# A change to a kernel

A Trainium2 kernel in raw Bass for eight cores. Each change is traced through the code before it is run; then its result is given, and at the end why.

## The inputs

From the reference program:

~~~python
D_MODEL = 1024
BATCH = 16
SEQ = 256
DEPTH = 1
DEC_BATCH = 8
DEC_SEQ = 1024
PAST_LEN = 512
GRID_W = 64
N_DIFF_HEADS = 6
DIFF_HEAD_DIM = 64
DIFF_V_DIM = 2 * DIFF_HEAD_DIM
N_FOURIER_HEADS = 4
FOURIER_HEAD_DIM = 64
D_FOURIER = N_FOURIER_HEADS * FOURIER_HEAD_DIM
D_ATTN = N_DIFF_HEADS * DIFF_V_DIM
D_MIX = D_FOURIER + D_ATTN
D_QK = N_DIFF_HEADS * 2 * DIFF_HEAD_DIM
D_IN = D_FOURIER + 2 * D_QK + D_ATTN
D_FF = 2816
CONV_W = 3
ROPE_THETA = 10000.0
EPS = 1e-6
Q_BLOCK = 128
def setup_inputs(seed: int = 0) -> dict:
    key = jax.random.key(seed)
    ks = jax.random.split(key, 26)
    f32 = jnp.float32
    def nrm(k, shape, s):
        return jax.random.normal(k, shape, f32) * s
    return {
        'x_prompt': nrm(ks[0], (BATCH, SEQ, D_MODEL), 1.0),
        'x_sample': nrm(ks[1], (DEC_BATCH, DEC_SEQ, D_MODEL), 1.0),
        'cache_k': nrm(ks[2], (DEC_BATCH, DEPTH, N_DIFF_HEADS, PAST_LEN, 2, DIFF_HEAD_DIM), 1.0),
        'cache_v': nrm(ks[3], (DEC_BATCH, DEPTH, N_DIFF_HEADS, PAST_LEN, DIFF_V_DIM), 1.0),
        'c': nrm(ks[4], (DEC_BATCH, D_MODEL), 1.0),
        'c_ctx': nrm(ks[5], (D_MODEL,), 1.0),
        'norm1_g': 1.0 + nrm(ks[6], (DEPTH, D_MODEL), 0.02),
        'norm2_g': 1.0 + nrm(ks[7], (DEPTH, D_MODEL), 0.02),
        'w_ada': nrm(ks[8], (DEPTH, D_MODEL, 6 * D_MODEL), 0.5 * D_MODEL ** -0.5),
        'b_ada': nrm(ks[9], (DEPTH, 6 * D_MODEL), 0.02),
        'w_in': nrm(ks[10], (DEPTH, D_MODEL, D_IN), D_MODEL ** -0.5),
        'q_norm_g': 1.0 + nrm(ks[11], (DEPTH, DIFF_HEAD_DIM), 0.02),
        'k_norm_g': 1.0 + nrm(ks[12], (DEPTH, DIFF_HEAD_DIM), 0.02),
        'lam_q1': nrm(ks[13], (DEPTH, DIFF_HEAD_DIM), 0.1),
        'lam_k1': nrm(ks[14], (DEPTH, DIFF_HEAD_DIM), 0.1),
        'lam_q2': nrm(ks[15], (DEPTH, DIFF_HEAD_DIM), 0.1),
        'lam_k2': nrm(ks[16], (DEPTH, DIFF_HEAD_DIM), 0.1),
        'subln_g': 1.0 + nrm(ks[17], (DEPTH, DIFF_V_DIM), 0.02),
        'w_out': nrm(ks[18], (DEPTH, D_MIX, D_MODEL), D_MIX ** -0.5),
        'w_gate': nrm(ks[19], (DEPTH, D_MODEL, D_FF), D_MODEL ** -0.5),
        'w_up': nrm(ks[20], (DEPTH, D_MODEL, D_FF), D_MODEL ** -0.5),
        'conv_w': nrm(ks[21], (DEPTH, CONV_W, D_FF), CONV_W ** -0.5),
        'conv_b': nrm(ks[22], (DEPTH, D_FF), 0.02),
        'w_down': nrm(ks[23], (DEPTH, D_FF, D_MODEL), D_FF ** -0.5),
    }
~~~

## The kernel

This version passes the check below. Parts that the changes do not touch are left out, as marked.

~~~python
import numpy as np
import ml_dtypes
import concourse.bass as bass
import concourse.mybir as mybir
from concourse.bass_utils import run_bass_kernel_spmd
from contextlib import ExitStack
F32 = mybir.dt.float32
BF16 = mybir.dt.bfloat16
AF = mybir.ActivationFunctionType
ALU = mybir.AluOpType
D = 1024
H = 6
DFF = 2816
NFC = DFF // 128
# ... lines 15 to 17 left out
NTOK = 1536
NV = 171
V_BADA, V_N1, V_N2, V_CS, V_CC, V_CW, V_CB, V_QG, V_KG, V_SG = 0, 48, 56, 64, 72, 80, 146, 168, 169, 170
def build_nc():
    nc = bass.Bass("TRN2", target_bir_lowering=False)
    def din(name, shape, dt=F32):
        return nc.dram_tensor(name, list(shape), dt, kind="ExternalInput").ap()
    def dout(name, shape, dt=F32):
        return nc.dram_tensor(name, list(shape), dt, kind="ExternalOutput").ap()
# ... lines 27 to 31 left out
    w_ada = din("w_ada", [24, 128, 8, 256])
# ... lines 33 to 46 left out
    with es:
# ... lines 48 to 52 left out
        def bank(i, n=512, off=0):
            return ps_all[:, i * 512 + off: i * 512 + off + n]
        vec = sb("vec", [128, NV])
        cbf = sb("cbf", [128, 4, 128], BF16)
        blk64, ones_bf, ident, perm = cbf[:, 0, :], cbf[:, 1, :], cbf[:, 2, :], cbf[:, 3, :]
        mods = sb("mods", [128, 6, 8, 2])
        G1 = sb("G1", [128, 8, 2])
        G2 = sb("G2", [128, 8, 2])
        sT = sb("sT", [128, 8, 2], BF16)
        lam_t = sb("lam_t", [128, 8])
        lamb = sb("lamb", [128, 256])
        epsc = sb("epsc", [128, 1])
        tmp16 = sb("tmp16", [128, 3, 16])
        dftc = sb("dftc", [128, 256], BF16)[:]
# ... lines 67 to 73 stand in the diff
            for s_ in shape[1:]:
                n *= s_
            if dt == F32:
                assert off + 4 * n <= ARENA_BYTES
                ap = arena[:, off // 4: off // 4 + n]
            else:
                assert off + 2 * n <= ARENA_BYTES
                ap = arena[:, off // 4: off // 4 + n // 2].bitcast(BF16)
            if len(shape) == 3:
                ap = ap.rearrange("p (a b) -> p a b", a=shape[1])
            elif len(shape) == 4:
                ap = ap.rearrange("p (a b c) -> p a b c", a=shape[1], b=shape[2])
            return ap
        x = [carve(b * 16384, [128, 8, 512]) for b in range(3)]
        hT = carve(49152, [128, 8, NTOK], BF16)
        mixT = hT
        wa0 = [carve(R0 + q * 4096, [128, 8, 256], BF16) for q in range(8)]
# ... lines 91 to 97 stand in the diff
        xfT = carve(R0 + 55584, [128, 2, NTOK], BF16)
        win_slots = [carve(R0 + 61728 + i * 8192, [128, 8, 512], BF16) for i in range(3)]
        sq_r = [carve(R0 + 86304 + i * 1024, [128, 512], BF16) for i in range(2)]
        qnb_r = [carve(R0 + 88352 + i * 1024, [128, 512], BF16) for i in range(2)]
        ln_r = [carve(R0 + 90400 + i * 2048, [128, 512]) for i in range(2)]
        qn_r = [carve(R0 + 94496 + i * 2048, [128, 512]) for i in range(2)]
        t1_r = [carve(R0 + 98592 + i * 2048, [128, 512]) for i in range(2)]
        ropeT = carve(R0 + 102688, [128, 2, 1024])
        cosT, sinT = ropeT[:, 0, :], ropeT[:, 1, :]
        vst_r = [carve(R0 + 113024 + i * 3072, [128, 768]) for i in range(2)]
        kst_r = [carve(R0 + 119168 + i * 2048, [128, 512]) for i in range(2)]
        kT_cache = carve(R0 + 123264, [128, 6, 512], BF16)
        V_cache = carve(R0 + 61728, [128, 4, 6, 130], BF16)
# ... lines 111 to 115 left out
        OS = [carve(oS + i * 4128, [128, 8, 129]) for i in range(2)]
# ... lines 117 to 128 left out
        rs = [carve(oS + i * 128 + 96, [128, 4]) for i in range(2)]
        tsc = [carve(oS + i * 128 + 112, [128, 4]) for i in range(2)]
# ... lines 131 to 142 stand in the diff
        wd = [carve(R0 + o_, [128, NFC, 128], BF16) for o_ in wd_off]
        neglam = lam_t[:, 5:6]
        sgs = lam_t[:, 6:7]
        d_vec, d_cbf, d_lamb = [sem("d_" + n) for n in ("vec", "cbf", "lamb")]
        d_x = [sem("d_x%d" % i) for i in range(3)]
        d_wa0 = [sem("d_wa0_%d" % i) for i in range(8)]
        d_wa1 = [sem("d_wa1_%d" % i) for i in range(4)]
        d_win = [sem("d_win%d" % i) for i in range(3)]
        d_rope, d_dftc, d_dftp, d_dfts, d_vc, d_wout, d_ck = [
            sem("d_" + n) for n in ("rope", "dftc", "dftp", "dfts", "vc", "wout", "ck")]
# ... lines 153 to 160 left out
        ada_mm = sem("ada_mm")
        ada_ev = sem("ada_ev")
        s_G = sem("s_G")
# ... lines 164 to 190 left out
        f2_mm = sem("f2_mm")
# ... lines 192 to 195 left out
        av_mm = sem("av_mm")
# ... lines 197 to 211 left out
        f_ok = sem("f_ok")
        op_mm = sem("op_mm")
        x1_ok = sem("x1_ok")
        sq2_ok = sem("sq2_ok")
        ss2_mm = sem("ss2_mm")
        ln2_ok = sem("ln2_ok")
        rs2_ok = sem("rs2_ok")
        xn2_ok = sem("xn2_ok")
        h2_d = sem("h2_d")
        h2_a = sem("h2_a")
        g_mm = sem("g_mm")
        u_mm = sem("u_mm")
# ... lines 224 to 229 left out
        order = [(m, b) for b in range(3) for m in range(4)] + [(m, b) for m in range(4, 14) for b in range(3)]
        order = [mb for mb in order if mb[0] < 2] + [mb for mb in order if mb[0] >= 2]
# ... lines 232 to 239 stand in the diff
        def rope_no(u):
            return sum(1 for x_ in range(6, u) if order[x_][1] < 2)
# ... lines 242 to 248 left out
        groups = []
        for hh in range(H):
            groups.append(("s", hh, 0))
            groups.append(("p", hh, 1024))
        for hh in range(H):
            groups.append(("s", hh, 512))
        NG = len(groups)
        aun = []
        for gi, (kind, hh, q0) in enumerate(groups):
# ... lines 258 to 260 left out
        NA = len(aun)
        pairs = [(0, 1), (2, 3)]
        av_at = []
        end_step = [0] * NG
        u_next = 0
        while u_next < NA:
            t = len(av_at)
            here = []
            while u_next < NA and u_next <= t - 2 and len(here) < (2 if t - u_next > 2 else 1):
                gi, ti, first, last = aun[u_next]
                if first and gi > 0 and t < end_step[gi - 1] + 2:
                    break
                if last:
                    end_step[gi] = t
                here.append(u_next)
                u_next += 1
# ... lines 277 to 288 stand in the diff
                return kT_own[:, hh, 1024 + 256 * p_ + ti * 128: 1024 + 256 * p_ + (ti + 1) * 128]
            if ti >= 8:
                return kT_cache[:, hh, (ti - 8) * 128:(ti - 7) * 128]
            return kT_own[:, hh, ti * 128:(ti + 1) * 128]
        def v_tile(g, ti, qb):
            kind, hh, q0 = groups[g]
            if kind == "p":
# ... lines 296 to 308 left out
        def pe_program(h):
            def ada_part(j, slots, landed, done, bk):
                for qq in range(4):
                    h.wait_ge(landed[qq], done)
                    for c2 in range(2):
                        c = 2 * qq + c2
                        for k in range(8):
                            ins = h.matmul(bank(bk, 2, 2 * c), slots[qq][:, k, c2 * 128:(c2 + 1) * 128], sT[:, k, :], start=(k == 0), stop=(k == 7))
                    ins.then_inc(ada_mm, 1)
            def sumsq1(b):
                h.wait_ge(sq1_ok, 2 * b + 2)
                for k in range(8):
                    ins = h.matmul(bank(b), ones_bf, sq1[:, k, :], start=(k == 0), stop=(k == 7))
                ins.then_inc(ss1_mm, 1)
# ... lines 323 to 329 left out
            for t in range(NU + 4):
# ... lines 331 to 348 left out
                step = units[t]
                if step[0] == "q":
                    m, b, u = step[1:]
# ... lines 352 to 360 left out
                        h.wait_ge(qn_ok, u - 8)
                    for k in range(8):
# ... lines 363 to 378 stand in the diff
                    h.wait_ge(v_eva, i - 1)
                    h.wait_ge(v_evd, i - 1)
                for k in range(8):
                    h.matmul(bank(B6, 256), hT[:, k, i * 128:(i + 1) * 128], win_slots[0][:, k, 256:512], start=(k == 0), stop=(k == 7))
                for k in range(8):
                    ins = h.matmul(bank(B7), hT[:, k, i * 128:(i + 1) * 128], win_slots[1][:, k, :], start=(k == 0), stop=(k == 7))
                ins.then_inc(v_mm, 1)
# ... lines 386 to 388 left out
            for i in range(12):
# ... lines 390 to 396 left out
                for fc in range(2):
                    ins = h.matmul(bank(i % 4, 256, fc * 256), xfT[:, fc, i * 128:(i + 1) * 128], dftc, start=True, stop=True)
                ins.then_inc(fu_mm, 1)
# ... lines 400 to 402 left out
            for n, (fc, tiles, table, ns, tok0, c0, ncol) in enumerate(f2):
# ... lines 404 to 410 left out
                for jl, j in enumerate(tiles):
                    for cs in range(2):
                        ins = h.matmul(bank(n % 4, ncol), u_tok[:, j, fc * 256 + cs * 128: fc * 256 + cs * 128 + 128],
# ... lines 414 to 423 stand in the diff
            def scores(t):
                g, ti, first, last = aun[t]
                kind, hh, q0 = groups[g]
# ... lines 427 to 429 left out
                halves = [(0, 0, 512)] if kind == "s" else [(0, 0, 256), (1, 256, 256)]
                for p_, c0, n in halves:
                    kt = k_tile(g, ti, p_)
                    q = qT[:, hh, q0 + c0:q0 + c0 + n]
                    h.matmul(bank(pr[0], n, c0), kt[0:64, :], q[0:64, :], start=True, stop=True)
                    ins = h.matmul(bank(pr[1], n, c0), kt[64:128, :], q[64:128, :], start=True, stop=True)
                ins.then_inc(qk_mm, 1)
            def weighted_values(u):
                g, ti, first, last = aun[u]
                E = E_r[u % NE]
                h.wait_ge(e_ok, u + 1)
                for r in range(8):
# ... lines 442 to 444 left out
                    ins = h.matmul(o_region(r), E[:, r // 4, qb * 128:(qb + 1) * 128], v_tile(g, ti, qb),
                                   start=first and r % 3 == 0, stop=last, skip_group_check=True)
                    if last and r in (2, 5):
                        ins.then_inc(o_mm, 1)
                ins.then_inc(av_mm, 1)
# ... lines 450 to 452 left out
            h.wait_ge(f2_eva, 4)
            h.wait_ge(f2_evd, 4)
# ... lines 455 to 496 stand in the diff
                        h.wait_ge(uT_ok, 3 * (f - 2) + b + 2)
                for k in range(8):
# ... lines 499 to 518 stand in the diff
                for b in range(3):
                    up_block(f, b)
            for j in range(24):
# ... lines 522 to 527 left out
                for f in range(NFC):
# ... lines 529 to 532 left out
                    ins = h.matmul(bank(down_bank(j)), wd[d_][:, f, :], uT[:, f, b * 512:(b + 1) * 512], start=(f == 0), stop=(f == NFC - 1))
                ins.then_inc(dn_mm, 1)
        def down_bank(j):
            return (6 * NFC + j) % 8
        def act_program(h):
            cond = vec[:, V_CS:V_CS + 16]
            h.wait_ge(d_vec, 16)
            h.activation(out=tmp16[:, 0, :], in_=cond, func=AF.Exp, scale=-1.0).then_inc(s_cexp, 1)
            h.wait_ge(s_eps, 1)
            def rstd_of(b):
                h.wait_ge(ss1_mm, b + 1)
                h.activation(out=rstd1[b], in_=bank(b), func=AF.Ln, scale=1.0 / D, bias=epsc[:]).then_inc(ln1_ok, 1)
                h.wait_ge(ln1_ok, b + 1)
                h.activation(out=rstd1[b], in_=rstd1[b], func=AF.Exp, scale=-0.5).then_inc(rs1_ok, 1)
            def h_odd(b):
                cnd = 0 if b < 2 else 1
                h.wait_ge(xn_ok, b + 1)
                if b == 0:
                    h.wait_ge(s_G, 1)
                    h.wait_ge(ada_ev, 2)
                for k in range(5, 8):
                    h.activation(out=hT[:, k, b * 512:(b + 1) * 512], in_=xn[b][:, k, :], func=AF.Identity,
                                 scale=G1[:, k, cnd:cnd + 1], bias=mods[:, 0, k, cnd:cnd + 1]).then_inc(h_a, 1)
# ... lines 556 to 566 left out
            for t in range(NU + 4):
                c_ = q_unit(t - 2)
                if c_ and c_[0] >= 2:
# ... lines 570 to 577 left out
                    h.activation(out=ln_r[r], in_=ln_r[r], func=AF.Exp, scale=-0.5).then_inc(rs_ok, 1)
                s_ = q_unit(t - 1)
                if s_:
# ... lines 581 to 584 left out
                    else:
# ... lines 586 to 588 left out
                        h.activation(out=sq_r[u % 2], in_=bank(u % 3), func=AF.Square).then_inc(sq_ok, 1)
# ... lines 590 to 613 left out
                h.activation(out=u_tok[:, i, :], in_=bank(i % 4), func=AF.Copy).then_inc(fu_eva, 1)
            for n, (fc, tiles, table, ns, tok0, c0, ncol) in enumerate(f2):
# ... lines 616 to 621 stand in the diff
                h.wait_ge(qk_mm, t + 1)
                if t >= NE:
                    h.wait_ge(av_mm, t - NE + 1)
                h.activation(out=E.rearrange("p c n -> p (c n)"), in_=ps_all[:, pr[0] * 512: pr[0] * 512 + 1024],
                             func=AF.Exp, scale=0.125).then_inc(e_ok, 1)
                for g in range(NG):
                    if ln_at[g] == t:
                        h.wait_ge(f_vv, g + 1)
# ... lines 630 to 659 stand in the diff
                w1 = vec[:, V_CW + 22 + f:V_CW + 22 + f + 1]
                cb = vec[:, V_CB + f:V_CB + f + 1]
                t1 = t1f[f % 2]
                g0 = ffn_bank(f, 0)
                h.wait_ge(g_mm, 3 * f + 2)
                if f >= 2:
                    h.wait_ge(uT_ok, 3 * (f - 1))
                h.activation(out=t1[:, 0:1024], in_=ps_all[:, g0 * 512:g0 * 512 + 1024], func=AF.Identity, scale=w1, bias=cb).then_inc(t1_a, 1)
                h.wait_ge(g_mm, 3 * f + 3)
                h.activation(out=t1[:, 1024:1536], in_=bank(ffn_bank(f, 2)), func=AF.Identity, scale=w1, bias=cb).then_inc(t1_a, 1)
                h.wait_ge(cv_ok, 4 * f + 4)
                h.activation(out=t1, in_=t1, func=AF.Silu).then_inc(si_ok, 1)
        def dve_program(h):
            cond = vec[:, V_CS:V_CS + 16]
            h.memset(epsc[:], EPS).then_inc(s_eps, 1)
            h.wait_ge(s_cexp, 1)
            h.tensor_scalar(out=tmp16[:, 1, :], in0=tmp16[:, 0, :], scalar1=1.0, scalar2=None, op0=ALU.add).then_inc(s_pre, 1)
# ... lines 677 to 679 left out
            h.tensor_tensor(out=sT[:].rearrange("p k c -> p c k"), in0=cond.rearrange("p (c k) -> p c k", c=2),
                            in1=tmp16[:, 2, :].rearrange("p (c k) -> p c k", c=2), op=ALU.mult).then_inc(s_pre, 1)
# ... lines 682 to 684 left out
            h.tensor_tensor(out=lamjunk[:].rearrange("p (a b) -> p a b", a=2), in0=lv[:, :, 0, :], in1=lv[:, :, 1, :], op=ALU.mult).then_inc(s_pre, 1)
            h.wait_ge(s_pre, 4)
            h.tensor_reduce(out=lam_t[:, 0:2], in_=lamjunk[:].rearrange("p (a b) -> p a b", a=2), axis=mybir.AxisListType.X, op=ALU.add).then_inc(s_pre, 1)
            h.wait_ge(s_cexp, 2)
            h.tensor_tensor(out=lam_t[:, 4:5], in0=lam_t[:, 2:3], in1=lam_t[:, 3:4], op=ALU.subtract).then_inc(s_pre, 1)
            h.wait_ge(s_pre, 6)
            h.tensor_scalar(out=lam_t[:, 5:6], in0=lam_t[:, 4:5], scalar1=LAM_INIT, scalar2=-1.0, op0=ALU.add, op1=ALU.mult).then_inc(s_pre, 1)
# ... lines 692 to 698 stand in the diff
                h.wait_ge(ada_ev, evicted)
                h.scalar_tensor_tensor(out=Gm[:], in0=mods[:, j, :, :], scalar=1.0, in1=vec[:, vcol:vcol + 8].unsqueeze(2).to_broadcast([128, 8, 2]),
                                       op0=ALU.add, op1=ALU.mult).then_inc(s_G, 1)
            def xn_of(b):
                h.wait_ge(rs1_ok, b + 1)
                h.tensor_tensor(out=xn[b], in0=x[b], in1=rstd1[b].unsqueeze(1).to_broadcast([128, 8, 512]), op=ALU.mult).then_inc(xn_ok, 1)
            def h_even(b):
                cnd = 0 if b < 2 else 1
                h.wait_ge(xn_ok, b + 1)
                for k in range(5):
                    h.tensor_scalar(out=hT[:, k, b * 512:(b + 1) * 512], in0=xn[b][:, k, :], scalar1=G1[:, k, cnd:cnd + 1],
                                    scalar2=mods[:, 0, k, cnd:cnd + 1], op0=ALU.mult, op1=ALU.add).then_inc(h_d, 1)
# ... lines 711 to 714 left out
            h.wait_ge(s_G, 1)
            h.wait_ge(ada_ev, 2)
# ... lines 717 to 722 left out
            for t in range(NU + 4):
                d = q_unit(t - 4)
                if d and d[0] >= 2 and d[1] < 2:
# ... lines 726 to 732 left out
                    h.tensor_tensor(out=qn_r[r], in0=bank(5), in1=sinT[:, b * 512:(b + 1) * 512], op=ALU.mult).then_inc(t2_ok, 1)
                    h.wait_ge(t2_ok, w + 1)
                    h.tensor_tensor(out=dst[:, hh, b * 512:(b + 1) * 512], in0=t1_r[r], in1=qn_r[r], op=ALU.add).then_inc(qk_ok, 1)
                c_ = q_unit(t - 2)
                if c_ and c_[0] >= 2:
                    m, b, u = c_
                    r = u % 2
                    gcol = vec[:, V_QG:V_QG + 1] if m < 8 else vec[:, V_KG:V_KG + 1]
                    h.wait_ge(rs_ok, u - 5)
                    if b == 2 and m < 8:
                        h.scalar_tensor_tensor(out=qT[:, m - 2, 1024:1536], in0=bank(u % 3), scalar=gcol, in1=ln_r[r], op0=ALU.mult, op1=ALU.mult).then_inc(qn_ok, 1)
                    elif b == 2:
# ... lines 745 to 747 left out
                        h.scalar_tensor_tensor(out=kst_r[m % 2], in0=bank(u % 3), scalar=gcol, in1=ln_r[r], op0=ALU.mult, op1=ALU.mult).then_inc(qn_ok, 1)
                    else:
                        w = rope_no(u)
                        if rope_before(u) > 0:
                            h.wait_ge(qk_ok, rope_before(u))
# ... lines 753 to 761 stand in the diff
                h.wait_ge(v_mm, i + 1)
                if i < 8:
                    h.tensor_copy(out=V_own[:, i, 2:6, 0:128], in_=bank(B7).rearrange("p (h d) -> p h d", d=128)).then_inc(v_evd, 1)
                else:
# ... lines 766 to 769 left out
                    h.wait_ge(v_evd, i + 1)
# ... lines 771 to 777 stand in the diff
            for n, (fc, tiles, table, ns, tok0, c0, ncol) in enumerate(f2):
# ... lines 779 to 785 stand in the diff
                of = o.rearrange("p r d -> p (r d)")
                h.wait_ge(o_mm, 2 * g + 1)
                h.tensor_copy(out=of[:, 0:387], in_=bank(4, 387)).then_inc(o_ev, 1)
                h.wait_ge(o_mm, 2 * g + 2)
                h.tensor_copy(out=of[:, 387:774], in_=bank(5, 387)).then_inc(o_ev, 1)
                h.wait_ge(av_mm, u_last + 1)
# ... lines 792 to 797 stand in the diff
                h.tensor_tensor(out=rsq[s_], in0=rz[s_][:, 0:4], in1=rz[s_][:, 0:4], op=ALU.mult).then_inc(f_rsq, 1)
                h.wait_ge(f_rho, g + 1)
# ... lines 800 to 805 stand in the diff
                h.tensor_reduce(out=ssq[s_], in_=wsq, axis=mybir.AxisListType.X, op=ALU.add).then_inc(f_ss, 1)
                h.wait_ge(f_ss, g + 1)
                h.wait_ge(f_rsq, g + 1)
                h.tensor_tensor(out=vv[s_], in0=ssq[s_], in1=rsq[s_], op=ALU.mult).then_inc(f_vv, 1)
            def scaled(g):
                s_ = g % 2
                h.wait_ge(f_rs, g + 1)
                h.tensor_tensor(out=tsc[s_], in0=rs[s_], in1=rz[s_][:, 0:4], op=ALU.mult).then_inc(f_t, 1)
                h.wait_ge(f_t, g + 1)
                h.tensor_tensor(out=on_r[s_], in0=w_r[s_], in1=tsc[s_].unsqueeze(2).to_broadcast([128, 4, 128]), op=ALU.mult).then_inc(f_on, 1)
            def to_mix(g):
# ... lines 817 to 852 stand in the diff
                w0 = vec[:, V_CW + f:V_CW + f + 1]
                w2 = vec[:, V_CW + 44 + f:V_CW + 44 + f + 1]
# ... lines 855 to 859 left out
                h.scalar_tensor_tensor(out=t1[:, 1:1024], in0=gs[:, 0:1023], scalar=w0, in1=t1[:, 1:1024], op0=ALU.mult, op1=ALU.add).then_inc(cv_ok, 1)
                h.scalar_tensor_tensor(out=taps(t1, 1, 256), in0=gp[:, :, 0:255], scalar=w0, in1=taps(t1, 1, 256), op0=ALU.mult, op1=ALU.add).then_inc(cv_ok, 1)
                h.wait_ge(cv_ok, 4 * f + 1)
                h.scalar_tensor_tensor(out=t1[:, 0:1023], in0=gs[:, 1:1024], scalar=w2, in1=t1[:, 0:1023], op0=ALU.mult, op1=ALU.add).then_inc(cv_ok, 1)
                h.wait_ge(cv_ok, 4 * f + 2)
                h.scalar_tensor_tensor(out=taps(t1, 0, 255), in0=gp[:, :, 1:256], scalar=w2, in1=taps(t1, 0, 255), op0=ALU.mult, op1=ALU.add).then_inc(cv_ok, 1)
                h.wait_ge(si_ok, f + 1)
                for b in range(3):
                    h.wait_ge(u_mm, 3 * f + b + 1)
                    h.tensor_tensor(out=uT[:, f, b * 512:(b + 1) * 512], in0=t1[:, b * 512:(b + 1) * 512], in1=bank(ffn_bank(f, 3 + b)), op=ALU.mult).then_inc(uT_ok, 1)
            for j in range(24):
                d_, b = j // 3, j % 3
                cnd = 0 if b < 2 else 1
                h.wait_ge(dn_mm, j + 1)
# ... lines 874 to 886 stand in the diff
                h.dma_start(out=win_slots[g % 3], in_=w_in[g]).then_inc(d_win[g % 3], 16)
            for qq in range(4):
                h.dma_start(out=wa0[qq], in_=w_ada[4 + qq]).then_inc(d_wa0[qq], 16)
            for qq in range(4):
                h.dma_start(out=wa0[4 + qq], in_=w_ada[qq]).then_inc(d_wa0[4 + qq], 16)
# ... lines 892 to 915 stand in the diff
                h.dma_start(out=wg_r[f % NGU], in_=w_gate[f]).then_inc(d_gu[f % NGU], 16)
                h.dma_start(out=wu_r[f % NGU], in_=w_up[f]).then_inc(d_gu[f % NGU], 16)
            h.wait_ge(f_ok, NG)
            for f in range(NGU):
                load_gu(f)
            h.wait_ge(op_mm, 24)
# ... lines 922 to 925 left out
            for d_, f in ((2, 17), (3, 19), (4, 20), (5, 21)):
                h.wait_ge(u_mm, 3 * f + 3)
# ... lines 928 to 931 left out
        def sp_program(h):
            h.dma_start(out=vec[:], in_=vecT).then_inc(d_vec, 16)
# ... lines 934 to 973 left out
def _consts():
    bf = ml_dtypes.bfloat16
    blk = np.zeros((128, 128), np.float32)
# ... lines 977 to 1064 left out
~~~

## The check

Each version is built for the chip and then run in the instruction-level simulator with its race detector on. The run must end, and the outputs must be finite and agree with the reference within bounds. A version can fail by a data race, a semaphore race, a deadlock, NaN or inf, wrong values, a read of memory that it has not written, or a refusal by the build. The simulator fills memory that was never written with NaN and refuses most reads of bytes that still belong to an earlier tile. The race detector takes semaphore waits and drains, with what follows from them, as order. Queue order serves between TensorE's matmuls and transposes, except in the row-tile case below; on another engine it does not order a compute instruction's write after an earlier compute instruction's read, whatever the distance. It also counts as data races, when nothing orders them, two engines on one PSUM bank and 32-partition quadrant, reads included; two matmuls from different row tiles of one tiling mode into one bank and quadrant; and two Pool instructions in which different Q7 cores both read or both write the same 16 partitions, the cores being counted from each operand's start partition. A wait on an engine's compute instruction covers its earlier compute instructions. Most reads of SBUF or PSUM bytes last written under another tensor's name are refused, padding included.

## Change 1, to the kernel above

~~~diff
--- before.py
+++ after.py
@@ -67,7 +67,7 @@
         dftp = sb("dftp", [128, 2, 512], BF16)[:]
         lamjunk = sb("lamjunk", [128, 128])
         R0 = 73728
-        ARENA_BYTES = R0 + 129408
+        ARENA_BYTES = R0 + 131456
         arena = sb("arena", [128, ARENA_BYTES // 4])
         def carve(off, shape, dt=F32):
             n = 1
@@ -91,7 +91,6 @@
         sq1 = carve(R0 + 53248, [128, 8, 512], BF16)
         xn = [carve(R0 + o_, [128, 8, 512]) for o_ in (36864, 86304, 102688)]
         rstd1 = [carve(R0 + 119072 + b * 2048, [128, 512]) for b in range(3)]
-        wa1 = [carve(R0 + q * 4096, [128, 8, 256], BF16) for q in range(4)]
         V_own = carve(R0, [128, 12, 6, 130], BF16)
         qT = carve(R0 + 18720, [128, 6, NTOK], BF16)
         kT_own = carve(R0 + 37152, [128, 6, NTOK], BF16)
@@ -131,12 +130,16 @@
         oS += 256
         assert oS <= R0 + 104736
         wout = carve(R0 + 104736, [128, 8, D], BF16)
+        wa1 = [carve(R0 + o_, [128, 8, 256], BF16) for o_ in (113024, 117120, 104736, 108832)]
+        sq2e = [carve(R0 + o_, [128, 512], BF16) for o_ in [12480 + k * 1024 for k in range(6)] + [55584, 56608]]
+        rstd2e = [carve(R0 + 57632 + i * 2048, [128, 512]) for i in range(2)]
+        xn2e = [carve(R0 + o_, [128, 512]) for o_ in (121120, 129408)]
         uT = carve(R0, [128, NFC, NTOK], BF16)
         NGU = 6
         wg_r = [carve(R0 + 67584 + i * 4096, [128, 8, 128], BF16) for i in range(NGU)]
         wu_r = [carve(R0 + 67584 + i * 4096 + 2048, [128, 8, 128], BF16) for i in range(NGU)]
         sq2 = [carve(R0 + 92160 + i * 1024, [128, 512], BF16) for i in range(3)]
-        rstd2 = [carve(R0 + 95232 + i * 2048, [128, 512]) for i in range(2)]
+        rstd2 = rstd2e + [carve(R0 + 95232, [128, 512])]
         xn2 = [carve(R0 + 99328 + i * 2048, [128, 512]) for i in range(2)]
         t1f = [carve(R0 + 104448 + i * 6144, [128, NTOK]) for i in range(2)]
         wd_off = [116736, 122368, 67584 + 16896, 67584, 67584 + 5632, 67584 + 11264, 116736, 122368]
@@ -232,8 +235,6 @@
         units = []
         for u, (m, b) in enumerate(order):
             units.append(("q", m, b, u))
-            if (m, b) in ((5, 2), (7, 2), (9, 2), (11, 2)):
-                units.append(("ada", 2 + (m - 5) // 2))
         NU = len(units)
         def q_unit(i):
             return units[i][1:] if 0 <= i < NU and units[i][0] == "q" else None
@@ -277,12 +278,51 @@
             assert u_next >= min(t, NA) - NE + 2
             av_at.append(here)
         NSTEP = len(av_at)
-        LN_AFTER, TR_AFTER = 5, 9
+        LN_AFTER, TR_AFTER = 7, 11
         ln_at = [min(end_step[g] + LN_AFTER, NA - 1) for g in range(NG)]
-        tr_at = [end_step[g] + TR_AFTER for g in range(NG)]
+        tr_step, ada_step, op_step, ss_step = [0] * NG, [0] * 16, [0] * 16, [0] * 2
+        b7_users = []
+        mix_of = {2: [g for g in range(NG) if groups[g][0] == "p"][-1], 0: [g for g in range(NG) if groups[g][2] == 0][-1]}
+        n_tr, n_ada, n_op, t = 0, 0, 0, 0
+        b7_next = 0
+        while n_tr < NG or n_op < 18:
+            if t >= b7_next:
+                blk = 2 if n_op < 9 else 0
+                if n_tr < NG and t >= end_step[n_tr] + TR_AFTER:
+                    tr_step[n_tr] = t
+                    b7_users.append(("tr", n_tr))
+                    n_tr += 1
+                    b7_next = t + 2
+                elif n_ada < 16 and t >= 4 + 5 * n_ada:
+                    ada_step[n_ada] = t
+                    b7_users.append(("ada", n_ada))
+                    n_ada += 1
+                    b7_next = t + 2
+                elif n_op < 18 and n_ada == 16 and n_tr > mix_of[blk] and t >= tr_step[mix_of[blk]] + 2:
+                    if n_op % 9 == 8 and t < op_step[n_op - n_op // 9 - 1] + 5:
+                        t += 1
+                        continue
+                    if n_op % 9 == 8:
+                        ss_step[n_op // 9] = t
+                        b7_users.append(("ss", n_op // 9))
+                    else:
+                        op_step[n_op - n_op // 9] = t
+                        b7_users.append(("op", n_op - n_op // 9))
+                    n_op += 1
+                    b7_next = t + 3
+            t += 1
+        b7_before = {b7_users[i]: b7_users[i - 1] for i in range(1, len(b7_users))}
+        ATT_STEPS = max(NSTEP, t + 3)
+        blocks = (2, 0, 1)
         fin_order = sorted([(end_step[g] + 0.5, "ev", g) for g in range(NG)]
+                           + [(end_step[g] + 0.6, "w", g) for g in range(NG)]
+                           + [(end_step[g] + 4.7, "sq", g) for g in range(NG)]
                            + [(end_step[g] + LN_AFTER + 1.5, "on", g) for g in range(NG)]
-                           + [(end_step[g] + TR_AFTER + 0.5, "mix", g) for g in range(NG)])
+                           + [(tr_step[g] + 0.5, "mix", g) for g in range(NG)]
+                           + [(ada_step[n] + 0.5, "ada", n) for n in range(16)]
+                           + [(ada_step[15] + 0.6, "g2", 0)]
+                           + [(op_step[j] + 2.5, "x1", j) for j in range(16)]
+                           + [(ss_step[0] + 5.5 + 1.5 * k, "h2", k) for k in range(8)])
         def k_tile(g, ti, p_):
             kind, hh, q0 = groups[g]
             if kind == "p":
@@ -363,16 +403,10 @@
                         ins = h.matmul(bank(u % 3), win_slots[g % 3][:, k, mc * 128:(mc + 1) * 128], hT[:, k, b * 512:(b + 1) * 512],
                                        start=(k == 0), stop=(k == 7))
                     ins.then_inc(pj_mm, 1)
-                else:
-                    j = step[1]
-                    h.wait_ge(ada_ev, j - 1 if j > 2 else 2)
-                    ada_part(j, wa1, d_wa1, 16 * (j - 1), 6 + j % 2)
             h.wait_ge(d_win[0], 32)
             h.wait_ge(d_win[1], 32)
             for i in range(12):
                 B6, B7 = (6, 7) if i % 2 == 0 else (3, 4)
-                if i == 0:
-                    h.wait_ge(ada_ev, 6)
                 if i == 1:
                     h.wait_ge(ln_ok, 36)
                 if i >= 2:
@@ -414,10 +448,44 @@
                                        table[:, jl, cs * ns + c0: cs * ns + c0 + ncol], start=(idx == 0), stop=(idx == 2 * len(tiles) - 1))
                         idx += 1
                 ins.then_inc(f2_mm, 1)
+            def bank7_free(user):
+                kind, n = b7_before.get(user, ("none", 0))
+                if kind == "tr":
+                    h.wait_ge(f_ok, n + 1)
+                if kind == "ada":
+                    h.wait_ge(ada_ev, 2 + n + 1)
+                if kind == "op":
+                    h.wait_ge(x1_ok, n + 1)
+                if kind == "ss":
+                    h.wait_ge(ln2_ok, n + 1)
+            def ada_quarter(n):
+                bank7_free(("ada", n))
+                h.wait_ge(d_wa1[n % 4], 16 * (n // 4 + 1))
+                for c2 in range(2):
+                    for k in range(8):
+                        ins = h.matmul(bank(7, 2, 2 * c2), wa1[n % 4][:, k, c2 * 128:(c2 + 1) * 128], sT[:, k, :], start=(k == 0), stop=(k == 7))
+                ins.then_inc(ada_mm, 1)
+            def out_proj(j, part):
+                b, m = blocks[j // 8], j % 8
+                if part == 0:
+                    bank7_free(("op", j))
+                    h.wait_ge(f_ok, mix_of[b] + 1)
+                    h.wait_ge(d_wout, 16)
+                for k in ((0, 1, 2), (3, 4, 5), (6, 7))[part]:
+                    ins = h.matmul(bank(7), wout[:, k, m * 128:(m + 1) * 128], mixT[:, k, b * 512:(b + 1) * 512], start=(k == 0), stop=(k == 7))
+                if part == 2:
+                    ins.then_inc(op_mm, 1)
+            def sumsq2_all(i, part):
+                if part == 0:
+                    bank7_free(("ss", i))
+                    h.wait_ge(sq2_ok, 8 * i + 8)
+                for k in ((0, 1, 2), (3, 4, 5), (6, 7))[part]:
+                    ins = h.matmul(bank(7), ones_bf, sq2e[k], start=(k == 0), stop=(k == 7))
+                if part == 2:
+                    ins.then_inc(ss2_mm, 1)
             def transposes(g):
                 h.wait_ge(f_on, g + 1)
-                if g > 0:
-                    h.wait_ge(f_ok, g)
+                bank7_free(("tr", g))
                 for qb in range(4):
                     ins = h.matmul(bank(7, 128, qb * 128), on_r[g % 2][:, qb, :], ident, start=True, stop=True)
                 ins.then_inc(f_tr, 1)
@@ -455,42 +523,42 @@
             h.wait_ge(v_cast, 4)
             h.wait_ge(s_ones, 2)
             h.wait_ge(d_vc, 16)
-            for t in range(max(NSTEP, tr_at[-1] + 1)):
+            for t in range(ATT_STEPS):
                 if t < NA:
                     scores(t)
                 if t < NSTEP:
                     for u in av_at[t]:
                         weighted_values(u)
-                for g in range(NG):
-                    if tr_at[g] == t:
-                        transposes(g)
-            def sumsq2(j):
-                h.wait_ge(sq2_ok, j + 1)
-                if j % 8 == 0 and j >= 16:
-                    h.wait_ge(ln2_ok, j // 8 - 1)
-                h.matmul(bank(4 + (j // 8) % 2), ones_bf, sq2[j % 3], start=(j % 8 == 0), stop=(j % 8 == 7)).then_inc(ss2_mm, 1)
+                if t in tr_step:
+                    transposes(tr_step.index(t))
+                if t in ada_step:
+                    ada_quarter(ada_step.index(t))
+                for part in range(3):
+                    if t - part in op_step:
+                        out_proj(op_step.index(t - part), part)
+                    if t - part in ss_step:
+                        sumsq2_all(ss_step.index(t - part), part)
+            def sumsq2(m):
+                h.wait_ge(sq2_ok, 16 + m + 1)
+                h.matmul(bank(6), ones_bf, sq2[m % 3], start=(m == 0), stop=(m == 7)).then_inc(ss2_mm, 1)
             h.wait_ge(f_ok, NG)
             h.wait_ge(e_ok, NA)
-            h.wait_ge(d_wout, 16)
-            for j in range(24):
-                b, m = j // 8, j % 8
-                if j >= 4:
-                    h.wait_ge(x1_ok, j - 3)
+            h.wait_ge(ln2_ok, 2)
+            for m in range(8):
+                if m >= 3:
+                    h.wait_ge(x1_ok, 16 + m - 2)
                 for k in range(8):
-                    ins = h.matmul(bank(j % 4), wout[:, k, m * 128:(m + 1) * 128], mixT[:, k, b * 512:(b + 1) * 512],
+                    ins = h.matmul(bank((1, 4, 7)[m % 3]), wout[:, k, m * 128:(m + 1) * 128], mixT[:, k, 512:1024],
                                    start=(k == 0), stop=(k == 7))
                 ins.then_inc(op_mm, 1)
-                if j >= 2:
-                    sumsq2(j - 2)
-            sumsq2(22)
-            sumsq2(23)
+                if m >= 2:
+                    sumsq2(m - 2)
             def gate_block(f, b):
                 h.wait_ge(d_gu[f % NGU], 32 * (f // NGU + 1))
                 if f == 0:
-                    h.wait_ge(h2_d, 4 * b + 4)
-                    h.wait_ge(h2_a, 4 * b + 4)
-                    h.wait_ge(x1_ok, 24)
-                    h.wait_ge(ln2_ok, 3 if b == 2 else 1)
+                    h.wait_ge(h2_d, (12, 16, 8)[b])
+                    if b < 2:
+                        h.wait_ge(h2_a, 4 * b + 4)
                 else:
                     h.wait_ge(cv_ok, 4 * f)
                     if b < 2 and f >= 2:
@@ -499,20 +567,20 @@
                     ins = h.matmul(bank(ffn_bank(f, b)), wg_r[f % NGU][:, k, :], hT[:, k, b * 512:(b + 1) * 512], start=(k == 0), stop=(k == 7))
                 ins.then_inc(g_mm, 1)
             def up_block(f, b):
-                if f == 0:
-                    h.wait_ge(ln2_ok, 2 if b < 2 else 3)
-                elif b == 2:
+                if f > 0 and b == 2:
                     h.wait_ge(uT_ok, 3 * (f - 1) + 1)
                 for k in range(8):
                     ins = h.matmul(bank(ffn_bank(f, 3 + b)), wu_r[f % NGU][:, k, :], hT[:, k, b * 512:(b + 1) * 512], start=(k == 0), stop=(k == 7))
                 ins.then_inc(u_mm, 1)
+            gate_block(0, 2)
+            sumsq2(6)
+            up_block(0, 2)
+            sumsq2(7)
             gate_block(0, 0)
+            up_block(0, 0)
+            h.wait_ge(x1_ok, 24)
             gate_block(0, 1)
-            h.wait_ge(ln2_ok, 3)
-            up_block(0, 0)
             up_block(0, 1)
-            gate_block(0, 2)
-            up_block(0, 2)
             for f in range(1, NFC):
                 for b in range(3):
                     gate_block(f, b)
@@ -616,6 +684,11 @@
                 if n % 2 == 1:
                     h.wait_ge(f2_mm, n + 1)
                     h.activation(out=mixT[:, fc, tok0 + c0: tok0 + c0 + ncol], in_=bank(n % 4, ncol), func=AF.Copy).then_inc(f2_eva, 1)
+            def rstd_of_block(i):
+                h.wait_ge(ss2_mm, (1, 2, 10)[i])
+                h.activation(out=rstd2[i], in_=bank((7, 7, 6)[i]), func=AF.Ln, scale=1.0 / D, bias=epsc[:]).then_inc(ln2_ok, 1)
+                h.wait_ge(ln2_ok, i + 1)
+                h.activation(out=rstd2[i], in_=rstd2[i], func=AF.Exp, scale=-0.5).then_inc(rs2_ok, 1)
             for t in range(NA):
                 E = E_r[t % NE]
                 pr = pairs[t % 2]
@@ -630,30 +703,22 @@
                         h.activation(out=rs[g % 2], in_=vv[g % 2], func=AF.Ln, scale=1.0 / 128, bias=epsc[:]).then_inc(f_ln, 1)
                         h.wait_ge(f_ln, g + 1)
                         h.activation(out=rs[g % 2], in_=rs[g % 2], func=AF.Exp, scale=-0.5).then_inc(f_rs, 1)
-            def norm2(b):
-                cnd = 0 if b < 2 else 1
-                h.wait_ge(ss2_mm, 8 * b + 8)
-                if b == 2:
-                    h.wait_ge(xn2_ok, 8)
-                h.activation(out=rstd2[b % 2], in_=bank(4 + b % 2), func=AF.Ln, scale=1.0 / D, bias=epsc[:]).then_inc(ln2_ok, 1)
-                h.wait_ge(ln2_ok, b + 1)
-                h.activation(out=rstd2[b % 2], in_=rstd2[b % 2], func=AF.Exp, scale=-0.5).then_inc(rs2_ok, 1)
-            def h2_odd(b, k):
-                cnd = 0 if b < 2 else 1
-                h.wait_ge(xn2_ok, 8 * b + k + 1)
+                if t == ss_step[0] + 4:
+                    rstd_of_block(0)
+            def h2_odd(i, k):
+                b = blocks[i]
+                h.wait_ge(xn2_ok, 8 * i + k + 1)
                 h.activation(out=hT[:, k, b * 512:(b + 1) * 512], in_=xn2[k % 2], func=AF.Identity,
-                             scale=G2[:, k, cnd:cnd + 1], bias=mods[:, 3, k, cnd:cnd + 1]).then_inc(h2_a, 1)
-            for j in range(24):
-                b, m = j // 8, j % 8
-                h.wait_ge(x1_ok, j + 1)
-                if j >= 3:
-                    h.wait_ge(ss2_mm, j - 2)
-                h.activation(out=sq2[j % 3], in_=x[b][:, m, :], func=AF.Square).then_inc(sq2_ok, 1)
-                if b > 0 and m == 2:
-                    norm2(b - 1)
-                if b > 0 and m >= 4:
-                    h2_odd(b - 1, 2 * (m - 4) + 1)
-            norm2(2)
+                             scale=G2[:, k, 0:1], bias=mods[:, 3, k, 0:1]).then_inc(h2_a, 1)
+            rstd_of_block(1)
+            for m in range(8):
+                h.wait_ge(x1_ok, 16 + m + 1)
+                if m >= 3:
+                    h.wait_ge(ss2_mm, 2 + m - 2)
+                h.activation(out=sq2[m % 3], in_=x[1][:, m, :], func=AF.Square).then_inc(sq2_ok, 1)
+                if m % 2 == 1:
+                    h2_odd(1, m)
+            rstd_of_block(2)
             for k in range(1, 8, 2):
                 h2_odd(2, k)
             for f in range(NFC):
@@ -692,7 +757,7 @@
             h.tensor_scalar(out=lam_t[:, 6:7], in0=vec[:, V_SG:V_SG + 1], scalar1=1.0 - LAM_INIT, scalar2=None, op0=ALU.mult).then_inc(s_pre, 1)
             def ada_mods(g, j):
                 h.wait_ge(ada_mm, 4 * g + 4)
-                bk = (6, 7)[g] if g < 2 else 6 + j % 2
+                bk = 6 + g
                 h.tensor_tensor(out=mods[:, j, :, :], in0=bank(bk, 16).rearrange("p (c t) -> p c t", t=2),
                                 in1=vec[:, V_BADA + j * 8:V_BADA + j * 8 + 8].unsqueeze(2).to_broadcast([128, 8, 2]), op=ALU.add).then_inc(ada_ev, 1)
             def scale_of(Gm, j, vcol, evicted):
@@ -753,9 +818,6 @@
                         h.scalar_tensor_tensor(out=qn_r[r], in0=bank(u % 3), scalar=gcol, in1=ln_r[r], op0=ALU.mult, op1=ALU.mult).then_inc(qn_ok, 1)
                         h.wait_ge(qn_ok, u - 5)
                         h.tensor_tensor(out=t1_r[r], in0=qn_r[r], in1=cosT[:, b * 512:(b + 1) * 512], op=ALU.mult).then_inc(t1_ok, 1)
-                if t < NU and units[t][0] == "ada":
-                    ada_mods(units[t][1], units[t][1])
-            h.wait_ge(ada_ev, 6)
             h.memset(V_own[:, :, :, 128:129], 1.0).then_inc(s_ones, 1)
             for i in range(12):
                 B7 = 7 if i % 2 == 0 else 4
@@ -771,7 +833,6 @@
                     h.wait_ge(v_eva, i + 1)
                     h.tensor_copy(out=V_own[:, i, :, 0:128], in_=vst.rearrange("p (h d) -> p h d", d=128)).then_inc(v_cast, 1)
             h.memset(V_cache[:, :, :, 128:129], 1.0).then_inc(s_ones, 1)
-            scale_of(G2, 4, V_N2, 6)
             for i in range(1, 12, 2):
                 h.wait_ge(fu_mm, i + 1)
                 h.tensor_copy(out=u_tok[:, i, :], in_=bank(i % 4)).then_inc(fu_evd, 1)
@@ -779,7 +840,7 @@
                 if n % 2 == 0:
                     h.wait_ge(f2_mm, n + 1)
                     h.tensor_copy(out=mixT[:, fc, tok0 + c0: tok0 + c0 + ncol], in_=bank(n % 4, ncol)).then_inc(f2_evd, 1)
-            def evict_and_norm(g):
+            def evict(g):
                 s_ = g % 2
                 u_last = max(u for u in range(NA) if aun[u][0] == g)
                 o = OS[s_]
@@ -792,6 +853,9 @@
                 h.tensor_copy(out=of[:, 774:1032], in_=bank(6, 258)).then_inc(o_ev, 1)
                 h.wait_ge(o_ev, 3 * g + 3)
                 h.reciprocal(out=rz[s_].unsqueeze(2), in_=o[:, :, 128:129]).then_inc(f_rz, 1)
+            def combine(g):
+                s_ = g % 2
+                o = OS[s_]
                 h.wait_ge(f_rz, g + 1)
                 h.scalar_tensor_tensor(out=rho[s_].unsqueeze(2), in0=o[:, 0:4, 128:129], scalar=neglam, in1=rz[s_][:, 4:8].unsqueeze(2),
                                        op0=ALU.mult, op1=ALU.mult).then_inc(f_rho, 1)
@@ -800,6 +864,8 @@
                 for qb in range(4):
                     h.scalar_tensor_tensor(out=w_r[s_][:, qb, :], in0=o[:, 4 + qb, 0:128], scalar=rho[s_][:, qb:qb + 1], in1=o[:, qb, 0:128],
                                            op0=ALU.mult, op1=ALU.add).then_inc(f_w, 1)
+            def sum_of_squares(g):
+                s_ = g % 2
                 h.wait_ge(f_w, 4 * g + 4)
                 h.tensor_tensor(out=wsq, in0=w_r[s_], in1=w_r[s_], op=ALU.mult).then_inc(f_sq, 1)
                 h.wait_ge(f_sq, g + 1)
@@ -817,36 +883,56 @@
                 kind, hh, q0 = groups[g]
                 h.wait_ge(f_tr, g + 1)
                 h.tensor_scalar(out=mixT[:, 2 + hh, q0:q0 + 512], in0=bank(7), scalar1=sgs, scalar2=None, op0=ALU.mult).then_inc(f_ok, 1)
+            def ada_quarter_mods(n):
+                j, c0 = 2 + n // 4, 2 * (n % 4)
+                h.wait_ge(ada_mm, 8 + n + 1)
+                h.tensor_tensor(out=mods[:, j, c0:c0 + 2, :], in0=bank(7, 4).rearrange("p (c t) -> p c t", t=2),
+                                in1=vec[:, V_BADA + j * 8 + c0:V_BADA + j * 8 + c0 + 2].unsqueeze(2).to_broadcast([128, 2, 2]), op=ALU.add).then_inc(ada_ev, 1)
+            def residual(j, src_):
+                b, m = blocks[j // 8], j % 8
+                cnd = 0 if b < 2 else 1
+                h.wait_ge(op_mm, j + 1)
+                if j == 0:
+                    h.wait_ge(s_G, 2)
+                h.scalar_tensor_tensor(out=x[b][:, m, :], in0=src_, scalar=mods[:, 2, m, cnd:cnd + 1], in1=x[b][:, m, :],
+                                       op0=ALU.mult, op1=ALU.add).then_inc(x1_ok, 1)
+            def norm2_chunk(i, k):
+                b = blocks[i]
+                cnd = 0 if b < 2 else 1
+                n = 8 * i + k
+                ring = xn2e if i == 0 else xn2
+                h.wait_ge(rs2_ok, i + 1)
+                if i > 0 and k % 2 == 1 and n >= 10:
+                    h.wait_ge(h2_a, (n - 8) // 2)
+                if (i == 0 and k >= 2) or (i > 0 and k % 2 == 0 and n >= 10):
+                    h.wait_ge(h2_d, k - 1 if i == 0 else 8 + (n - 8) // 2)
+                h.tensor_tensor(out=ring[k % 2], in0=x[b][:, k, :], in1=rstd2[i], op=ALU.mult).then_inc(xn2_ok, 1)
+                if i == 0 or k % 2 == 0:
+                    h.wait_ge(xn2_ok, n + 1)
+                    h.tensor_scalar(out=hT[:, k, b * 512:(b + 1) * 512], in0=ring[k % 2], scalar1=G2[:, k, cnd:cnd + 1],
+                                    scalar2=mods[:, 3, k, cnd:cnd + 1], op0=ALU.mult, op1=ALU.add).then_inc(h2_d, 1)
             for key, what, g in fin_order:
                 if what == "ev":
-                    evict_and_norm(g)
+                    evict(g)
+                elif what == "w":
+                    combine(g)
+                elif what == "sq":
+                    sum_of_squares(g)
                 elif what == "on":
                     scaled(g)
+                elif what == "mix":
+                    to_mix(g)
+                elif what == "ada":
+                    ada_quarter_mods(g)
+                elif what == "g2":
+                    scale_of(G2, 4, V_N2, 18)
+                elif what == "x1":
+                    residual(g, bank(7))
                 else:
-                    to_mix(g)
-            def norm2_chunk(b, k):
-                cnd = 0 if b < 2 else 1
-                n = 8 * b + k
-                h.wait_ge(rs2_ok, b + 1)
-                if n >= 2 and k % 2 == 1:
-                    h.wait_ge(h2_a, n // 2)
-                if n >= 2 and k % 2 == 0:
-                    h.wait_ge(h2_d, n // 2)
-                h.tensor_tensor(out=xn2[k % 2], in0=x[b][:, k, :], in1=rstd2[b % 2], op=ALU.mult).then_inc(xn2_ok, 1)
-                if k % 2 == 0:
-                    h.wait_ge(xn2_ok, n + 1)
-                    h.tensor_scalar(out=hT[:, k, b * 512:(b + 1) * 512], in0=xn2[0], scalar1=G2[:, k, cnd:cnd + 1],
-                                    scalar2=mods[:, 3, k, cnd:cnd + 1], op0=ALU.mult, op1=ALU.add).then_inc(h2_d, 1)
-            h.wait_ge(s_G, 2)
-            for j in range(24):
-                b, m = j // 8, j % 8
-                cnd = 0 if b < 2 else 1
-                h.wait_ge(op_mm, j + 1)
-                h.scalar_tensor_tensor(out=x[b][:, m, :], in0=bank(j % 4), scalar=mods[:, 2, m, cnd:cnd + 1], in1=x[b][:, m, :],
-                                       op0=ALU.mult, op1=ALU.add).then_inc(x1_ok, 1)
-                if b > 0 and m >= 4:
-                    norm2_chunk(b - 1, 2 * (m - 4))
-                    norm2_chunk(b - 1, 2 * (m - 4) + 1)
+                    norm2_chunk(0, g)
+            for m in range(8):
+                residual(16 + m, bank((1, 4, 7)[m % 3]))
+                norm2_chunk(1, m)
             for k in range(8):
                 norm2_chunk(2, k)
             for f in range(NFC):
@@ -874,13 +960,10 @@
                 h.scalar_tensor_tensor(out=x[b][:, d_, :], in0=bank(down_bank(j)), scalar=mods[:, 5, d_, cnd:cnd + 1], in1=x[b][:, d_, :],
                                        op0=ALU.mult, op1=ALU.add).then_inc(y_ok, 1)
         def pool_program(h):
-            def load_wa1(j):
-                for qq in range(4):
-                    if j == 2:
-                        h.wait_ge(ada_mm, qq + 1)
-                    else:
-                        h.wait_ge(ada_mm, 4 * j - 4 + qq + 1)
-                    h.dma_start(out=wa1[qq], in_=w_ada[4 * j + qq]).then_inc(d_wa1[qq], 16)
+            def load_wa1(n):
+                if n >= 4:
+                    h.wait_ge(ada_mm, 8 + n - 3)
+                h.dma_start(out=wa1[n % 4], in_=w_ada[8 + n]).then_inc(d_wa1[n % 4], 16)
             def load_win(g):
                 if g >= 3:
                     h.wait_ge(pj_mm, last_unit(g - 3) + 1)
@@ -892,24 +975,33 @@
             load_win(0)
             load_win(1)
             load_win(2)
-            load_wa1(2)
             load_win(3)
-            load_wa1(3)
             load_win(4)
-            load_wa1(4)
-            load_wa1(5)
             h.wait_ge(h_d, 15)
             h.dma_start(out=kT_cache, in_=ck).then_inc(d_ck, 16)
             h.wait_ge(v_mm, 12)
             h.dma_start(out=V_cache[:, :, :, 0:128], in_=cv.rearrange("p a (h d) -> p a h d", d=128)).then_inc(d_vc, 16)
-            h.wait_ge(f2_mm, 8)
             h.wait_ge(d_nv[0], 32)
             h.wait_ge(d_nv[1], 32)
             h.wait_ge(v_cast, 4)
             h.wait_ge(d_nk[0], 48)
             h.wait_ge(d_nk[1], 48)
             h.wait_ge(kc_ok, 6)
+            load_wa1(0)
+            load_wa1(1)
+            h.wait_ge(f2_mm, 8)
+            for n in range(2, 16):
+                load_wa1(n)
+            h.wait_ge(ada_mm, 24)
             h.dma_start(out=wout, in_=w_out).then_inc(d_wout, 16)
+            u_p = max(u for u in range(NA) if groups[aun[u][0]][0] == "p")
+            h.wait_ge(av_mm, u_p + 1)
+            for j in range(16):
+                h.wait_ge(x1_ok, j + 1)
+                if j == 8:
+                    h.wait_ge(ss2_mm, 1)
+                xb = x[blocks[j // 8]][:, j % 8, :]
+                h.tensor_tensor(out=sq2e[j % 8], in0=xb, in1=xb, op=ALU.mult).then_inc(sq2_ok, 1)
             def load_gu(f):
                 if f >= NGU:
                     h.wait_ge(u_mm, 3 * (f - NGU) + 3)
~~~

### Trace

1. The diff, hunk by hunk.
- Arena: 2048 B larger; `wa1` moves to R0+113024, 117120, 104736, 108832; new `sq2e`, `rstd2e`, `xn2e`; `rstd2` has three entries.
- Units: the "ada" units leave the projection.
- Schedule: `LN_AFTER, TR_AFTER = 7, 11`; `tr_step`, `ada_step`, `op_step`, `ss_step` share bank 7; `fin_order` grows.
- PE: `bank7_free`, `ada_quarter`, `out_proj`, `sumsq2_all`; the attention loop runs `ATT_STEPS`; block 1's out-projection uses banks 1, 4, 7, its sum bank 6; gate/up order changes.
- ACT: `rstd_of_block(0)` inside the attention loop, `rstd_of_block(1)` and `rstd_of_block(2)` after it.
- DVE: `evict`, `combine`, `sum_of_squares` split; `ada_quarter_mods`, `residual` and `norm2_chunk` move.
- Pool: quarter loads of `wa1`, later `wout`, 16 squares into `sq2e`.

2. Space. `xn2e[1]` ends at 129408 + 2048 = 131456, exactly `ARENA_BYTES` less R0. The larger `sb` adds 2 KiB.

3. Overlaps. `sq2e[0..5]` cover 12480..18624, the prompt tiles 8..11 of `V_own` (1560 B each). Pool waits `av_mm, u_p + 1`, so the prompt reads are over. `sq2e[6..7]` and `rstd2e` lie in `xfT`, 55584..61728, whose matmuls precede attention on PE. `xn2e[0]` at 121120 starts where `wout` ends and overlaps `kst_r`, whose stores Pool awaits through `d_nk` before loading `wa1`; DVE comes later through `ada_mm`. `xn2e[1]` is new space. These close.

4. `wa1` reuse. Load n=4 waits `ada_mm` 8+4-3 = 9, which is quarter 0's increment after the first eight. Load 15 waits 20, quarter 11's. `d_wa1[n % 4]` reaches 16·(n//4+1). `wout` waits `ada_mm` 24, so all quarters are read. Slots 0 and 1 load before `f2_mm` 8; they lie over `vst_r`/`kst_r`, covered by `d_nv`, `d_nk` and `v_cast`. Whether a DFT table lies there is in lines left out (111 to 115).

5. Does `sq2_ok` mix Pool and ACT increments in one wait? The wait for 16 is in `sumsq2_all(1)`; ACT's first increment comes after `rstd_of_block(1)`, which waits `ss2_mm` 2, and that follows the wait for 16. Ordered. Pool's reuse at j=8 waits `ss2_mm` 1. All Pool operands start at partition 0, so core k stays on its own 16 partitions.

6. Schedule by hand. `k_tile` shows 12 tiles for a sample group (8 own, 4 cached) and 2 for a prompt group, so NA = 156 (lines 258 to 260 are left out). `end_step`: 13, 15, 27, 29, ..., 83, 85, then 97, 109, 121, 133, 145, 157. Transposes of groups 10 and 11 land at 94 and 96. The last ada quarter is at 79. The ops start at 98: 98, 101, 104, 107; the transpose of group 12 takes 110; then 112, 115, 118; group 13's takes 121; op 7 is at 123. The sum has to satisfy t ≥ 123 + 5, so `ss_step[0]` = 128 and `b7_next` = 131.

7. The next bank 7 user. At t = 131 group 14's transpose is not due (121 + 11 = 132). `n_op` is 9, `blk` is 0, `mix_of[0]` is 10, and `tr_step[10]` is 94, so ("op", 8) is placed at 131. `b7_before[("op", 8)]` is therefore ("ss", 0).

8. Does PE pass step 131? In that step PE issues `scores(131)`, bringing `qk_mm` to 132, then `out_proj(8, 0)`, whose `bank7_free(("op", j))` executes `h.wait_ge(ln2_ok, n + 1)`, that is `ln2_ok` ≥ 1. That wait stands on PE's in-order stream ahead of `scores(132)`.

9. Who gives `ln2_ok` 1? Only `rstd_of_block(0)` on ACT, called under `if t == ss_step[0] + 4`, so at t = 132, at the end of the loop body. The body of t = 132 begins with `h.wait_ge(qk_mm, t + 1)`, that is `qk_mm` ≥ 133. The 133rd increment is from `scores(132)`, issued in PE's step 132 only. ACT waits for PE's step 132, and PE waits in step 131 for ACT. Nothing else increments `ln2_ok` or `qk_mm` in the printed lines: `scores` is called once per step and increments once.

10. Does the cycle depend on the hidden group lengths? The step after `ss` is `b7_next = t + 3`. At ss+3 either a transpose is due, or an op goes in, since block 0's last mix was dozens of steps earlier. Either has ("ss", 0) as predecessor and waits `ln2_ok` at PE step ss+3, while ACT releases it only after `qk_mm` ss+5, needing `scores(ss+4)`. A wait at step ss+4 would pass, because `scores` comes first in a step; ss+3 is one step too early. The sum itself does run: parts at 128, 129, 130 need only `sq2_ok` 8 through Pool and `x1_ok` 8, due on DVE at key 125.5. So the stall falls exactly here.

11. Other places, briefly. DVE's keys: `h2` 0 at 133.5 needs `rs2_ok` 1 from the same ACT trip, so DVE stalls as well. Buffers `w_r` and `rz` for group g are rewritten after the mix of g−2 (for instance mix 8 at 81.5, combine 10 at 83.6), so `f_tr` covers the read. The second sum at 163 has the transpose of group 17 at 168 behind it, and ACT reaches `rstd_of_block(1)` after its loop with no further scores needed, so that one has no cycle.

12. Weighing. The buffer moves, the shared semaphore and the DVE reordering close. The pair in steps 8 and 9 waits on each other on every schedule, about five sixths through attention, before any output is formed. The forecast is that the run stops there, PE on `ln2_ok` and ACT on `qk_mm`.

Verdict before the run: it deadlocks (chance of passing: 4 in 100).

### Result

The version deadlocked.

~~~text
DeadlockException: Deadlock detected!
simulate(): machine quiescent with 5 timeline(s) still parked — deadlock:
  Core 0: ACT waits for PE, PE waits for ACT.
  Core 0: ACT is stuck at I-6798 (EventSemaphore, just before kernel.py:698): qk_mm (Sem183) is 133 and must be >= 134. PE I-3539 (Matmult, kernel.py:503) would add 1, but comes 8 instructions after I-3531, where PE is stuck; 22 more instructions would add to it.
  Core 0: PE is stuck at I-3531 (EventSemaphore, just before kernel.py:475): ln2_ok (Sem206) is 0 and must be >= 1. ACT I-6802 (Activation, kernel.py:689) would add 1, but comes 4 instructions after I-6798, where ACT is stuck; 2 more instructions would add to it.
  Core 0: DVE is stuck at I-7944 (EventSemaphore, just before kernel.py:849): o_mm (Sem187) is 30 and must be >= 31. PE I-3558 (Matmult, kernel.py:513) would add 1, but comes 27 instructions after I-3531, where PE is stuck; 5 more instructions would add to it.
  Core 0: PL is stuck at I-208 (EventSemaphore, just before kernel.py:1004): x1_ok (Sem203) is 8 and must be >= 9. DVE I-7957 (TensorScalarPtr, kernel.py:897) would add 1, but comes 13 instructions after I-7944, where DVE is stuck; 15 more instructions would add to it.
  Core 0: SP is stuck at I-82 (EventSemaphore, just before kernel.py:1052): y_ok (Sem218) is 0 and must be >= 1. DVE I-8474 (TensorScalarPtr, kernel.py:960) would add 1, but comes 530 instructions after I-7944, where DVE is stuck; 23 more instructions would add to it.
~~~

## Trying a fix

Steps 8 to 10 found it. With ss_step[0] = 129, PE waits ln2_ok 1 in step 132; ACT waits qk_mm 134 at t = 133. The release needs t = 132. Separately, PE's f = 0 order 2, 0, 1 breaks ACT's g_mm 2 and DVE's u_mm 2 waits.

~~~diff
--- before.py
+++ after.py
@@ -704,5 +704,5 @@
                         h.wait_ge(f_ln, g + 1)
                         h.activation(out=rs[g % 2], in_=rs[g % 2], func=AF.Exp, scale=-0.5).then_inc(f_rs, 1)
-                if t == ss_step[0] + 4:
+                if t == ss_step[0] + 3:
                     rstd_of_block(0)
             def h2_odd(i, k):
@@ -727,5 +727,5 @@
                 t1 = t1f[f % 2]
                 g0 = ffn_bank(f, 0)
-                h.wait_ge(g_mm, 3 * f + 2)
+                h.wait_ge(g_mm, 3 * f + 2 if f > 0 else 3)
                 if f >= 2:
                     h.wait_ge(uT_ok, 3 * (f - 1))
@@ -952,5 +952,5 @@
                 h.wait_ge(si_ok, f + 1)
                 for b in range(3):
-                    h.wait_ge(u_mm, 3 * f + b + 1)
+                    h.wait_ge(u_mm, 3 * f + b + 1 if f > 0 else 3)
                     h.tensor_tensor(out=uT[:, f, b * 512:(b + 1) * 512], in0=t1[:, b * 512:(b + 1) * 512], in1=bank(ffn_bank(f, 3 + b)), op=ALU.mult).then_inc(uT_ok, 1)
             for j in range(24):
~~~

At t = 132 ACT needs only scores(132), which PE issues before its bank 7 wait, and the sum ended in step 131. At f = 0 both readers now wait for the third increment, so banks of block 1 are complete; PE needs neither reader to finish f = 0. No space changes. The remaining risk is an overlap in left-out lines, or a race in the rearranged tail that the stall hid. Chance of passing: 77 in 100.

The patched version passed the check.

The run confirms that the patched version ends and agrees with the reference; it was not run on a chip. The patch cures the stall. The two f = 0 waits were not tested alone, so their need rests on the printed order. For block 0's `u_mm` wait the third increment is more than is needed. Moving the next bank 7 user to the sum plus 5 would also break this cycle.

- "The release needs t = 132": t = 131 would serve too, since PE's step 131 issues the sum's last part.
- "needs only `scores(132)`": that trip also waits on `av_mm` and, for the sum, on `ss2_mm` 1; PE supplies both before its bank 7 wait.

## Why change 1 failed

The deciding rule comes from the code: two in-order streams, each holding the increment that the other awaits. Before the change the sums of squares stood after the attention loop, so no trip of that loop on ACT had to free bank 7 for PE.

The second fault has its own rule: a count that one engine's matmuls raise on one semaphore names work only by its order of issue. Before the change PE issued blocks 0, 1, 2 at f = 0, so `g_mm` 2 covered banks 0 and 1, and `u_mm` 2 covered block 1. With block 2 first, block 1 is the third increment of both, while ACT and DVE would read its banks after the second. The deadlocked run never reached these lines.

A chip would hang too: the Trainium skill's page on debugging hangs lists unsatisfiable semaphore waits as a cause, and its TensorE page says that matmuls stay in program order.

The trace in hindsight. The forecast was right, and steps 8 to 10 reached the true cycle. The `end_step` values are one step early from group 1 on, and with them the transposes of groups 10 to 17, the ops and the sums; the last ada quarter at 79 and mix 8 at 81.5 are right. Step 1 lists the changed gate/up order, and no later step checks its waits; the patched version raises two of them.

- Step 6: "13, 15, 27, 29, ..., 83, 85, then 97, 109, 121, 133, 145, 157". Unit 13 goes at t = 16, so 13, 16, 28, 30, ..., 84, 86, 98, 110, 122, 134, 146, 158. The transposes at 94, 96, 110 and 121 are at 95, 97, 111 and 122, each op is one step later than given, and the sum is at 129, not 128.
- Step 7: "placed at 131"; it is 132. "121 + 11 = 132" is 122 + 11 = 133, and `tr_step[10]` is 95, not 94.
- Step 8: "`qk_mm` to 132"; the message has 133. PE waits in step 132, after `scores(132)` and ahead of `scores(133)`.
- Step 9: "`qk_mm` ≥ 133"; it is 134. ACT's trip is t = 133 and needs `scores(133)`, from PE's step 133. "Nothing else increments `ln2_ok`" is false: `rstd_of_block(1)` and `rstd_of_block(2)` do too, but later on ACT, behind the same stall.
- Step 10: "128, 129, 130" are 129, 130, 131, and "125.5" is 126.5.
- Step 11: "`h2` 0 at 133.5"; it is 134.5, and DVE stops earlier, on `o_mm` 31. "163" and "168" are 164 and 169; "combine 10 at 83.6" is 84.6.
- Step 12: "before any output is formed" is not shown; the stores that Pool awaits through `d_nv` and `d_nk` had ended before.

NA = 156 rested on left-out lines; 133 plus 23 remaining increments confirms it.

To carry over. When a change gives one PSUM bank to several users by a step table, check for each handover that the engine releasing the bank does so in a trip whose own waits do not need, directly or through other engines, work that the next user's engine issues after it waits. What counts is the distance between the two steps: a shift of both by one leaves the cycle as it is. When a change reorders the work behind a counting semaphore, recount every wait on it.
